# A change to a kernel

A Trainium2 kernel in raw Bass. Each change is traced through the code before it is run; then its result is given, and at the end why.

## The inputs

From the reference program:

~~~python
D_MODEL = 1024
BATCH = 1
SEQ = 256
DEPTH = 1
CHUNK = 64
Q_BLOCK = 128
SB_HEADS = 8
SB_HEAD_DIM = 64
DA_HEADS = 4
DA_HEAD_DIM = 64
SB_WIDTH = SB_HEADS * SB_HEAD_DIM
DA_WIDTH = DA_HEADS * 2 * DA_HEAD_DIM
IN_WIDTH = 3 * SB_WIDTH + 3 * DA_WIDTH
N_BRANCH = 2
ROPE_THETA = 500000.0
ROPE_DIM = DA_HEAD_DIM // 4
D_FF = ((8 * D_MODEL // 3 + 255) // 256) * 256
EPS = 1e-6
NEG_INF = -1e30
DEPTH_2 = 2
N_A = DEPTH_2 // 2
N_B = DEPTH_2 - N_A
RMS_EPS = 1e-6
FOX_HEADS = 16
FOX_HEAD_DIM = D_MODEL // FOX_HEADS
FOX_WIDTH = FOX_HEADS * FOX_HEAD_DIM
MLA_HEADS = 16
MLA_NOPE = 64
MLA_ROPE = 32
MLA_V = 64
KV_RANK = 4 * MLA_V
Q_RANK = 12 * MLA_V
ROPE_THETA_2 = 10000.0
D_FF_2 = ((8 * D_MODEL // 3 + 255) // 256) * 256
_drawn_inputs = setup_inputs
def setup_inputs(seed=0):
    out = dict(first_inputs(seed))
    for name, value in second_inputs(seed + 1).items():
        if name != "x":
            out[name + "_2"] = value
    return out
def setup_inputs(seed=0):
    import zlib
    import numpy as np
    out = dict(_drawn_inputs(seed))
    spreads = {}
    factors = {'g_q': 4.433,
     'g_k': 5.702,
     'lam_q1': 8.0,
     'lam_k2': 2.751,
     'g_sub': 4.644,
     'b_gate': 8.0,
     'g_ffn': 3.568,
     'attn_norm_2': 6.24,
     'ffn_norm_2': 3.477,
     'kv_norm_2': 8.0,
     'ckv_norm_2': 8.0,
     'cq_norm_2': 8.0,
     'final_norm_2': 2.785}
    for name, (base, spread) in spreads.items():
        noise = np.random.default_rng([zlib.crc32(name.encode()), seed]).standard_normal(out[name].shape)
        drawn = base * np.exp(spread * noise) if base else spread * noise
        out[name] = __import__('jax').numpy.asarray(drawn.astype(out[name].dtype))
    for name, factor in factors.items():
        out[name] = (out[name] * factor).astype(out[name].dtype)
    return out
~~~

## The kernel

This version passes the check below. Parts that the changes do not touch are left out, as marked.

~~~python
from contextlib import ExitStack
import numpy as np
import concourse.bass as bass
from concourse import mybir
P = 128
TOK = 256
D = 1024
NC = D // P
DFF = ((8 * D // 3 + 255) // 256) * 256
NG = DFF // 256
SLAB = 1024
SLOTS = 6
# ... lines 13 to 18 stand in the diff
NORMS = 7
LAMBDA_INIT = 0.2
TWO_PI = (6.28125, 0.0019350051879882812, 3.0199157663e-07)
SB, DA, GATE, BRANCH, WOUT, FFN1 = 0, 12, 24, 40, 48, 56
FOX = FFN1 + 6 * NG
FOXO = FOX + 24
FFN2 = FOXO + 8
DQ = FFN2 + 6 * NG
KVA = DQ + 6
G0 = KVA + 3
UK = G0 + 3
UV = UK + 2
GAP = UV + 2
UQ = GAP + 1
MLAO = UQ + 9
FFN3 = MLAO + 8
NSLAB = FFN3 + 6 * NG
V_GAIN = 0
V_BGATE = 64
V_CKV = 80
V_CQ = 82
V_GQ = 88
V_GK = 89
V_GSUB = 90
V_LAM = 91
V_BF = V_LAM + 256
V_WF = V_BF + 16
V_END = V_WF + 128
C_ID = 0
C_ONES = 128
C_PAIR = 256
C_ROT = 384
C_TRI = 512
C_NEG = 640
C_TRIF = 768
C_MCHUNK = 1024
C_MCAUSAL = 1408
C_COS = 1792
C_SIN = 2048
C_COLS = 2304
C_END = 2307
SB_AT = {DA + 3 * c: c for c in range(4)}
DA_AT = {GATE + 1 + 3 * h: h for h in range(4)}
FOX_AT = {FOX + s: k for k, s in enumerate((6, 8, 10, 12, 15, 17, 21, 23))}
MLA_STEPS = "V0 V1 R1 A1 B1 R2 A2 B2 R3 A3 B3".split()
MLA_ROWS = len(MLA_STEPS)
MLA_AT = {2 * k: k for k in range(8)}
MLA_LAST = 14
def trunk(nc, xT_d, slab_d, vec_d, con_d, pos_d, out_d):
    f32, f32r, i32 = mybir.dt.float32, mybir.dt.float32r, mybir.dt.int32
    ALU, ACT = mybir.AluOpType, mybir.ActivationFunctionType
    with ExitStack() as ctx:
        def sb(name, shape, dt=f32):
            return ctx.enter_context(nc.sbuf_tensor(name, shape, dt))
        def sem(name):
            return ctx.enter_context(nc.semaphore(name))
# ... lines 75 to 79 left out
        a_hi, a_lo = a_pair[:, :, 0:TOK], a_pair[:, :, TOK:2 * TOK]
# ... lines 81 to 88 left out
        sq = sb("sq", [P, 2 * TOK])
# ... lines 90 to 92 left out
        sumsq = sb("sumsq", [P, TOK])
# ... lines 94 to 100 left out
        bank = [ctx.enter_context(nc.psum_tensor(f"bank{i}", [P, 512], f32)) for i in range(8)]
        def span(t, a, n):
            return t[:, a:a + n]
# ... lines 104 to 106 left out
        sb_v = span(arena, 2048, 1024).rearrange("p (t n) -> p t n", t=2)
        da_q, da_k = chunks(arena, 3072, 4), chunks(arena, 4096, 4)
        da_v = span(arena, 5120, 1024).rearrange("p (t n) -> p t n", t=2)
        gates = chunks(arena, 6144, 16)
        fox_q, fox_k = chunks(arena, 0, 8), chunks(arena, 2048, 8)
        fox_v = span(arena, 4096, 2048).rearrange("p (t n) -> p t n", t=2)
        mla_q, mla_k = chunks(arena, 0, 16), chunks(arena, 4096, 16)
        mla_v = span(arena, 8192, 2048).rearrange("p (t n) -> p t n", t=2)
        eps_v = span(arena, 8192, TOK)
        k_rope = span(arena, 3840, TOK)
# ... lines 117 to 121 left out
        sp_hi, sp_lo = (span(arena_r, at, 1024).rearrange("p (e n) -> p e n", e=2) for at in (4096, 5120))
        osq_hi, osq_lo = span(arena_r, 4096, TOK), span(arena_r, 5120, TOK)
        tri = span(arena_r, 6144, 2 * P)
        pick = sb("pick", [P, HEADS], f32r)
        decay = span(arena_r, 6144, 384)
# ... lines 127 to 130 left out
        wf = span(vec, V_WF, 128).rearrange("p (k h) -> p k h", h=HEADS)
        wf_split = sb("wf_split", [P, NC, 32], f32r)
        wf_hi, wf_lo = wf_split[:, :, 0:16], wf_split[:, :, 16:32]
        ident = span(con, C_ID, P)
        ones = span(con, C_ONES, P)
        eps = span(con, C_COLS, 1)
# ... lines 137 to 149 left out
        sum_done, r_ready, col_ready = sem("sum_done"), sem("r_ready"), sem("col_ready")
# ... lines 151 to 184 left out
        sq_made, sq_added, sq_first = sem("sq_made"), sem("sq_added"), sem("sq_first")
# ... lines 186 to 191 left out
        def latent(i):
            if i < 6:
                return span(vec, V_CQ + i, 1), cq_hi[:, i, :], cq_lo[:, i, :]
            return span(vec, V_CKV + i - 6, 1), ckv_hi[:, i - 6, :], ckv_lo[:, i - 6, :]
        def lat_bank(i):
            return half((4, 0, 1, 2)[i % 4], 0)
        def gain(m, c):
            return span(vec, V_GAIN + 8 * m + c, 1)
        def half(b, i):
            return bank[b][:, i * TOK:(i + 1) * TOK]
# ... lines 202 to 208 left out
        def soft_bank(g):
            if g < HEADS:
                return bank[4 if g % 2 else 6]
            k = (g - HEADS) // 2
            if g % 2:
                return bank[3 if 2 * k < MLA_ROWS else 4]
            return bank[6]
# ... lines 216 to 220 left out
        def da_pair(side, j):
            return span(arena, (3072, 4096)[side] + 2 * TOK * j, 2 * TOK)
        PAIR_SUMS = ((1, 0), (0, 0), (1, 1), (0, 1))
        def pair_bank(side, j):
            return bank[(1, 0)[side] if j else 3]
# ... lines 226 to 248 left out
        def add_index(m):
            return 7 * m + (6 if m > 4 else 0)
# ... lines 251 to 330 left out
            ffn_loads(FFN3, 1)
            for i, (c, count) in enumerate(OUT_PARTS[:-1]):
                sp.wait_ge(out_ready, i + 1)
                sp.dma_start(out_d[:, c:c + count, :], outT[:, c:c + count, :]).then_inc(out_done, 16)
            sp.wait_ge(out_done, 16 * len(OUT_PARTS))
        @block.tensor
        def _(pe):
            def mm(out, lhsT, rhs, start):
                return nc.tensor.matmul(out, lhsT, rhs, start=start, stop=True, skip_group_check=True)
            def by_weights(slot, col, out, x_hi, x_lo, start):
                hi, lo = w_hi[:, slot, col:col + P], w_lo[:, slot, col:col + P]
                mm(out, hi, x_hi, start)
                mm(out, hi, x_lo, False)
                return mm(out, lo, x_hi, False)
            def by_tokens(hi, lo, out, x_hi, x_lo, start):
                mm(out, x_hi, hi, start)
                mm(out, x_lo, hi, False)
                return mm(out, x_hi, lo, False)
            def first_column_slabs(n, outs, m):
                pe.wait_ge(lo_made, n + len(outs))
                def product(i, k, low):
                    slot, w = (n + i) % SLOTS, slice(k * P, k * P + P)
                    if low:
                        return mm(outs[i], w_hi[:, slot, w], a_lo[:, k, :], False)
                    mm(outs[i], w_hi[:, slot, w], a_hi[:, k, :], k == 0)
                    mm(outs[i], w_lo[:, slot, w], a_hi[:, k, :], False)
                for k in range(NC + 1):
                    if k < NC:
                        pe.wait_ge(ahi_ready, 8 * m + k + 1)
                        product(0, k, False)
                    if k:
                        if len(outs) == 2:
                            product(1, k - 1, False)
                        pe.wait_ge(alo_ready, 8 * m + k)
                        last = [product(i, k - 1, True) for i in range(len(outs))]
                for ins in last:
                    ins.then_inc(slab_done, 1)
            def very_first_slabs():
                for i, ks in ((0, range(0, 4)), (0, range(4, 6)), (1, range(0, 4)), (0, range(6, 8)), (1, range(4, 8))):
                    for k in ks:
                        if k == 0:
                            pe.wait_ge(half_lo[i], 1)
                        if k == 4:
                            pe.wait_ge(lo_made, i + 1)
                        pe.wait_ge(alo_ready, k + 1)
# ... lines 376 to 384 stand in the diff
                last.then_inc(slab_done, 1)
            def row_slab(n, slot, x_hi, x_lo, first, free={}, order=range(NC), between=None):
                pe.wait_ge(lo_made, n + 1)
                for c in order:
                    if c in free:
                        pe.wait_ge(*free[c])
                    if between and c == 2:
                        between()
                    last = by_weights(slot, c * P, acc(c), x_hi, x_lo, first and c % 2 == 0)
                last.then_inc(slab_done, 1)
            def last_rows(n, xs, hi_ready, lo_ready, head=4):
                def ended(c, last):
                    if c in (1, 3, 5):
                        last.then_inc(acc_done, 1)
                s0, s1 = n % SLOTS, (n + 1) % SLOTS
                x_hi, x_lo = xs[1]
                pe.wait_ge(*lo_ready[0])
                pe.wait_ge(lo_made, n + 1)
                for c in range(head):
                    by_weights(s0, c * P, acc(c), *xs[0], False)
                pe.wait_ge(*hi_ready[1])
                pe.wait_ge(lo_made, n + 2)
                for c in range(head):
                    mm(acc(c), w_hi[:, s1, c * P:c * P + P], x_hi, False)
                    mm(acc(c), w_lo[:, s1, c * P:c * P + P], x_hi, False)
                pe.wait_ge(*lo_ready[1])
                for c in range(head):
                    ended(c, mm(acc(c), w_hi[:, s1, c * P:c * P + P], x_lo, False))
                for c in range(head, NC):
                    for j, slot in enumerate((s0, s1)):
                        last = by_weights(slot, c * P, acc(c), *xs[j], False)
                        if c == NC - 1:
                            last.then_inc(slab_done, 1)
# ... lines 418 to 430 stand in the diff
                slot = n % SLOTS
                if c < 4:
                    if J:
                        pe.wait_ge(qk_taken, 4 * J + c - 3)
                    first = J in (0, 4) and c == 0
                    if first and J:
                        first_column_slabs(n, [half(QK_BANK[i], 0) for i in range(2)], m)
                    elif first:
                        very_first_slabs()
                    elif J not in (0, 4) or c != 1:
                        column_slab(n, slot, qk_half(J, c))
                    return
                pe.wait_ge(lo_made, n + 1)
                if J and c == 4:
                    pe.wait_ge(v_taken, J)
                if J == 3 and c == 4:
                    pe.wait_ge(q_factor, 1)
                for k in range(4):
                    w = slice(k * TOK, (k + 1) * TOK)
                    for t in range(2):
                        x = (slice(None), 4 * (c - 4) + k, slice(t * P, t * P + P))
                        last = by_tokens(w_hi[:, slot, w], w_lo[:, slot, w], half(V_BANK, t), a_hi[x], a_lo[x],
                                         c == 4 and k == 0 and t == 0)
                last.then_inc(slab_done, 1)
            def sb_scores(c):
                pe.wait_ge(qk_taken, 8)
                if c:
                    pe.wait_ge(a_exp, 2 * c)
                rows = (slice(0, 64), slice(64, 128))
                for e, r in enumerate(rows):
                    mm(bank[6 + e][:, 0:256], sb_k[r, c, 0:P], sb_q[r, c, :], True)
                for e, r in enumerate(rows):
                    mm(bank[6 + e][:, 256:384], sb_k[r, c, P:TOK], sb_q[r, c, P:TOK], False).then_inc(z_done, 1)
            def sb_between(c):
                if c == 0:
                    pe.wait_ge(tri_made, 1)
                    pe.wait_ge(pad_clear, 2)
                for e in range(2):
                    b = bank[6 + e]
                    pe.wait_ge(sp_low, 2 * c + e + 1)
                    for part in (sp_hi, sp_lo):
                        mm(b[:, 0:384], tri[:, 0:P], part[:, e, 0:384], False)
                    for part in (sp_hi, sp_lo):
                        last = mm(b[:, 128:384], tri[:, P:2 * P], part[:, e, 256:512], False)
                    last.then_inc(incl_done, 1)
# ... lines 476 to 490 left out
            def da_norm_sum(i):
# ... lines 492 to 495 left out
                if side:
                    mm(pair_bank(side, j)[:, :], con[:, C_PAIR:C_PAIR + P], sq[:, :], True).then_inc(pair_sum, 1)
                    return
                pe.wait_ge(k_factor, j + 1)
                for c in range(2):
                    for t in range(2):
                        last = mm(pair_bank(side, j)[:, 4 * c + t:4 * c + t + 3:2], sq[:, c * TOK + t * P:c * TOK + t * P + P],
                                  con[:, C_PAIR:C_PAIR + P:64], True)
                last.then_inc(pair_sum, 1)
            def da_scores(h):
# ... lines 506 to 508 left out
                for e in range(2):
                    r = slice(64 * e, 64 * e + 64)
                    mm(bank[6 + e][:, 0:128], da_q[r, h, 0:P], da_k[r, h, 0:P], True)
                    last = mm(bank[6 + e][:, 128:384], da_q[r, h, P:TOK], da_k[r, h, :], False)
# ... lines 513 to 517 left out
            def da_turn(h):
# ... lines 519 to 521 left out
                turn(soft_p[:, 0, :], bank[0]).then_inc(dt_done, 1)
# ... lines 523 to 555 left out
                if k == 4:
                    pe.wait_ge(uk_taken, 2)
                pe.wait_ge(s_taken, HEADS + 2 * k)
                for g in (2 * k, 2 * k + 1):
                    for out, of_q, of_k in TILES:
                        last = mm(soft_bank(HEADS + g)[:, out], mla_q[:, g, of_q], mla_k[:, g, of_k], out.start == 0)
                    last.then_inc(s_done, 1)
            def turned(g):
                pe.wait_ge(p_ready, g + 1)
                if g:
                    pe.wait_ge(t_taken, g)
                turn(soft_p[:, g % 2, :], bank[7]).then_inc(t_done, 1)
            def outputs(k):
                if k < 8:
                    pe.wait_ge(v_taken, 4 + k // 2 + 1)
                pe.wait_ge(t_taken, 2 * k + 2)
                if k:
                    pe.wait_ge(o_lo, k)
                pair_values(fox_v if k < 8 else mla_v, k % 8, half(5, 0), o_done)
            def attend(n):
                for at, steps in ((SB_AT, {3: sb_values, 0: sb_scores, 2: sb_between}),
                                  (DA_AT, {0: da_scores, 2: da_turn, 3: da_values, 5: da_out_sum})):
                    for lag, step in steps.items():
                        if n - lag in at:
                            step(at[n - lag])
                if n - 3 in FOX_AT:
                    outputs(FOX_AT[n - 3])
                if n in FOX_AT:
                    fox_scores(FOX_AT[n])
                if n - 1 in FOX_AT:
                    turned(2 * FOX_AT[n - 1])
                if n - 2 in FOX_AT:
                    turned(2 * FOX_AT[n - 2] + 1)
            def mla_attend(n):
                if n == MLA_LAST + 2:
                    outputs(15)
                elif n - 3 in MLA_AT and n != MLA_LAST + 3:
                    if n == 3:
                        pe.wait_ge(uv_taken, 2)
                    outputs(8 + MLA_AT[n - 3])
                if n == MLA_LAST + 1:
                    turned(HEADS + 14)
                elif n - 2 in MLA_AT and n != MLA_LAST + 2:
                    turned(HEADS + 2 * MLA_AT[n - 2])
                if n in MLA_AT:
# ... lines 601 to 609 stand in the diff
                last.then_inc(slab_done, 1)
            def ff(p):
                return ff_hi[:, p, :], ff_lo[:, p, :]
            def ffn_round(f, base, i, last=False):
                n, q = base - 1 + 6 * i, 22 * f + 2 * i
                slot = [(base - 1 + c) % SLOTS for c in range(6)]
                for p in range(2):
                    pe.wait_ge(gu_taken, q + p - 1)
                    wide_slab(n + 3 * p, slot[3 * p], bank[4 + 2 * p])
                    pe.wait_ge(ff_made, q + p - 1)
                    if last and p:
                        column_slab(n + 4, slot[4], half(7, 0))
                    else:
                        wide_slab(n + 3 * p + 1, slot[3 * p + 1], bank[5 + 2 * p])
                    if p == 0:
                        pe.wait_ge(fflo_ready, q)
                        row_slab(n + 2, slot[2], *ff(1), False)
                if last:
                    last_rows(n + 5, [ff(0), ff(1)],
                              *([(done, q + 1), (done, q + 2)] for done in (ffhi_ready, fflo_ready)))
                    return
                pe.wait_ge(fflo_ready, q + 1)
                row_slab(n + 5, slot[5], *ff(0), False)
            def ffn(f, base):
                q = 22 * f
# ... lines 635 to 642 stand in the diff
                row_slab(base + 4, (base + 4) % SLOTS, *ff(0), True)
                with pe.Fori(1, NG - 1) as i:
                    ffn_round(f, base, i)
                ffn_round(f, base, NG - 1, last=True)
            def rows_out(base, xs, hi_ready, lo_ready, free={}, head=4):
                for c in range(NC - 2):
                    pe.wait_ge(*lo_ready(c))
                    row_slab(base + c, (base + c) % SLOTS, *xs(c), c == 0, {} if c else free)
                    attend(base + c)
                for n in range(base + NC - 2, base + NC + 2):
                    attend(n)
                last_rows(base + NC - 2, *([of(NC - 2), of(NC - 1)] for of in (xs, hi_ready, lo_ready)), head)
            pe.wait_ge(warm_ready, 1)
            for _ in range(WARM):
                mm(half(7, 0), soft_t[:, 0, 0:P], soft_t[:, 0, 0:TOK], True)
            for J in range(2):
                for c in range(6):
                    n = SB + 6 * J + c
                    qkv_slab(J, c, n, 0)
                    if n == 4:
                        norm_sum(0)
            for J in range(2, 4):
                for c in range(6):
                    n = DA + 6 * (J - 2) + c
                    qkv_slab(J, c, n, 0)
                    if J == 3 and c in (0, 2):
                        da_norm_sum(c // 2)
                    attend(n)
            for c in range(16):
                n = GATE + c
                if c >= 2:
                    pe.wait_ge(g_taken, c - 1)
                else:
                    pe.wait_ge(qk_taken, 16)
                column_slab(n, n % SLOTS, half(GATE_BANK[c % 2], 0))
                if c < 2:
                    da_norm_sum(2 + c)
                attend(n)
            for s in range(8):
                n, (j, side) = BRANCH + s, branch(s)
                if s == 0:
                    pe.wait_ge(sbo_lo, 4)
                    pe.wait_ge(g_taken, 15)
                if s == 1:
                    pe.wait_ge(ds_taken, 4)
                if s == 4:
                    pe.wait_ge(do_lo, 4)
                if s % 4 >= 2:
                    pe.wait_ge(branch_taken, s - 1)
                pe.wait_ge(lo_made, n + 1)
                hi, lo, b = (ob_hi, ob_lo, branch_bank(s)) if side else (oa_hi, oa_lo, branch_bank(s))
                for e in range(2):
                    for k in range(4):
                        last = by_weights(n % SLOTS, k * TOK + e * P, half(b, e), hi[:, k, :], lo[:, k, :], k == 0)
                last.then_inc(slab_done, 1)
                attend(n)
            rows_out(WOUT, lambda c: (b_hi[:, c, :], b_lo[:, c, :]), lambda c: (mhi_ready, c // 2 + 1),
                     lambda c: (mlo_ready, c // 2 + 1), head=2)
            ffn(0, FFN1)
            for J in range(4, 8):
                for c in range(6):
                    n = FOX + 6 * (J - 4) + c
                    qkv_slab(J, c, n, 2)
                    if n == FOX + 1:
                        pe.wait_ge(wf_ready, 1)
                        for k in range(NC):
                            mm(bank[7][0:32, TOK:2 * TOK], wf_split[:, k, :], a_hi[:, k, :], k == 0)
                            last = mm(bank[7][0:32, TOK:2 * TOK], wf_split[:, k, :], a_lo[:, k, :], False)
                        last.then_inc(f_raw, 1)
                    if n == FOX + 2:
                        norm_sum(2)
                    if n == FOX + 4:
                        pe.wait_ge(f_turned, 1)
                        for t in range(2):
                            last = nc.tensor.transpose(bank[7][:, 32 * t:32 * t + 32],
                                                       tmp[0:32, 0, t * P:(t + 1) * P], ident[0:32, 0:32])
                        last.then_inc(f_done, 1)
                    if n == FOX + 5:
                        pe.wait_ge(f_ready, 1)
                        out = bank[7][0:16, 256:512]
                        mm(bank[7][0:16, 128:256], forget[:, 64:80], con[:, C_TRIF:C_TRIF + P], True)
                        mm(out, forget[:, 64:80], con[:, C_TRIF:C_TRIF + TOK], True)
                        mm(out[:, P:TOK], forget[:, 80:96], con[:, C_TRIF:C_TRIF + P], False).then_inc(c_done, 1)
                    attend(n)
            rows_out(FOXO, lambda c: (fo_hi[:, c, :], fo_lo[:, c, :]), lambda c: (o_hi, c + 1),
                     lambda c: (o_lo, c + 1), free={0: (qk_taken, 32), 6: (v_taken, 8)})
            ffn(1, FFN2)
            for i in range(9):
                n = DQ + i
                if i >= 4:
                    pe.wait_ge(latlo_ready, i - 3)
# ... lines 734 to 744 stand in the diff
                    mm(half(7, 0), ones, sumsq[:, :], True).then_inc(latsum_done, 1)
            def keys_slab(e):
                m, banks = UK + e, kv_banks(e)
                if e:
                    pe.wait_ge(rope_ready, 2)
                else:
                    pe.wait_ge(latlo_ready, 8)
                pe.wait_ge(lo_made, m + 1)
                for k in range(2):
                    for c in range(4):
                        last = by_weights(m % SLOTS, 512 * k + P * c, half(banks[c // 2], c % 2),
                                          ckv_hi[:, k, :], ckv_lo[:, k, :], k == 0 and c % 2 == 0)
                last.then_inc(slab_done, 1)
            def values_slab(e):
                m, banks = UV + e - 2, kv_banks(e)
                pe.wait_ge(uk_taken, e - 1)
                if e == 3:
                    pe.wait_ge(uq_nope, 2)
                pe.wait_ge(lo_made, m + 1)
                for k in range(2):
                    for t in range(2):
                        w, x = slice(512 * k, 512 * k + 512), (slice(None), k, slice(t * P, t * P + P))
                        last = by_tokens(w_hi[:, m % SLOTS, w], w_lo[:, m % SLOTS, w],
                                         bank[banks[t]][:, :], ckv_hi[x], ckv_lo[x], k == 0)
                last.then_inc(slab_done, e - 1)
            def uq_step(step):
                n, out, pair = uq_slab(step), uq_bank(step), 2 * int(step[1]) + (step[0] == "B")
                if step == "R0":
                    pe.wait_ge(latlo_ready, 6)
                elif step[0] == "R":
                    pe.wait_ge(uk_taken, 2)
                    pe.wait_ge(uq_rotated, int(step[1]))
                elif pair < 2:
                    pe.wait_ge(ff_made, 22 * 2)
                elif pair < 5:
                    pe.wait_ge(uv_taken, (1, 1, 2)[pair - 2])
                else:
                    pe.wait_ge(uq_nope, 2 * pair - 4)
                pe.wait_ge(lo_made, n + 1)
                for b in range(6):
                    last = by_weights(n % SLOTS, b * P, out, cq_hi[:, b, :], cq_lo[:, b, :], b == 0)
                last.then_inc(slab_done, 1)
            uq_step("R0")
            pe.wait_ge(sq_added, add_index(5))
            pe.wait_ge(latr_ready, 1)
            mm(half(7, 0), ones, sumsq[:, :], True).then_inc(latsum_done, 1)
# ... lines 791 to 800 left out
            for c in range(NC):
                pe.wait_ge(o_lo, 8 + c + 1)
                n, hi, lo = MLAO + c, mo_hi[:, c, :], mo_lo[:, c, :]
                if c == 0:
                    row_slab(n, n % SLOTS, hi, lo, True, {0: (uq_nope, 12), 2: (uq_nope, 14), 4: (uq_nope, 16),
                                                          6: (s_taken, HEADS + 12)}, (0, 1, 2, 3, 6, 7, 4, 5))
                elif c < NC - 1:
                    row_slab(n, n % SLOTS, hi, lo, False,
                             between=(lambda: turned(HEADS + 15)) if MLA_ROWS + c == MLA_LAST + 2 else None)
                else:
                    pe.wait_ge(lo_made, n + 1)
                    for out in range(NC):
                        last = by_weights(n % SLOTS, out * P, acc(out), hi, lo, False)
# ... lines 814 to 819 left out
            for i, pair in enumerate((sumsq[:, :], sq[:, 0:TOK])):
                pe.wait_ge(fin_added, i + 1)
                mm(half(7, 0), ones, pair, i == 0)
            pe.wait_ge(pool_added, 1)
            mm(half(7, 0), ones, sq[:, TOK:2 * TOK], False)
            for c in (6, 7):
                pe.wait_ge(fin_squared, c + 1)
                last = mm(half(7, 0), ones, squared[:, c, :], False)
            last.then_inc(sum_done, 1)
        @block.scalar
        def _(act):
# ... lines 831 to 835 left out
            def split_hi(n, slot, turn):
                act.wait_ge(loaded[slot], 16 * (turn + 1))
                nc.scalar.activation(w_hi[:, slot, :], stage[:, slot, :], ACT.Copy).then_inc(hi_made, 1)
            def next_hi(n):
                m = n + SLOTS
                if m < NSLAB:
                    act.wait_ge(slab_done, n + 1)
                    act.wait_ge(loaded[m % SLOTS], 16 * (m // SLOTS + 1))
                    if m in UQ_STEP:
# ... lines 845 to 848 left out
                        hi, raw = uq_packed(w_hi, step), uq_raw(step)
                    else:
                        cols = (slice(None), m % SLOTS, slice(0, 8 if m == GAP else SLAB))
                        hi, raw = w_hi[cols], stage[cols]
                    nc.scalar.activation(hi, raw, ACT.Copy).then_inc(hi_made, 1)
            def inverse_rms(out, sums, count):
                chain(nc.scalar.activation(out, sums, ACT.Ln, scale=1.0 / count, bias=eps[0:out.shape[0], :]))
# ... lines 856 to 862 left out
            def square(x, index):
                if index >= 2:
                    act.wait_ge(sq_added, index - 1)
                nc.scalar.activation(sq[:, (index % 2) * TOK:(index % 2 + 1) * TOK], x, ACT.Square
                                     ).then_inc(sq_made, 1)
            def squares(m, chunks_):
                for c in chunks_:
                    if c == 0:
                        nc.scalar.activation(sumsq[:, :], xT[:, c, :], ACT.Square).then_inc(sq_first, 1)
                    else:
                        square(xT[:, c, :], add_index(m) + c - 1)
            def norm_start(m):
                for c in range(NC):
                    act.wait_ge(x_ready, 8 * (m - 1) + c + 1)
                    nc.scalar.activation(a_hi[:, c, :], xT[:, c, :], ACT.Copy, scale=gain(m, c)
                                         ).then_inc(ahi_ready, 1)
                    squares(m, (c,))
            def norm_end(m):
                act.wait_ge(sum_done, m + 1)
# ... lines 882 to 890 left out
            def latent_split(i):
                raw, (g, hi, _) = lat_bank(i), latent(i)
# ... lines 893 to 895 left out
                if i in (0, 6):
                    nc.scalar.activation(sumsq[:, :], raw, ACT.Square).then_inc(sq_first, 1)
                else:
                    square(raw, add_index(5) - 6 + (i - 1 if i < 6 else 5))
                nc.scalar.activation(hi, raw, ACT.Copy, scale=g).then_inc(lathi_ready, 1)
            def sb_log(c):
                for e in range(2):
                    act.wait_ge(z_done, 2 * c + e + 1)
                    t = soft_s[:, e, :]
                    chain(nc.scalar.activation(t, bank[6 + e][:, 0:384], ACT.Abs))
# ... lines 906 to 912 left out
            def sb_exp(c):
                for e in range(2):
                    act.wait_ge(incl_done, 2 * c + e + 1)
                    nc.scalar.activation(soft_t[:, e, :], bank[6 + e][:, 0:384], ACT.Exp).then_inc(a_exp, 1)
# ... lines 917 to 928 left out
            def da_turned(h):
                act.wait_ge(dt_done, h + 1)
                nc.scalar.activation(soft_t[:, h % 2, :], bank[0][:, 0:384], ACT.Copy).then_inc(dt_taken, 1)
# ... lines 932 to 953 left out
            def turned(g):
                act.wait_ge(t_done, g + 1)
                nc.scalar.activation(soft_t[:, g % 2, :], bank[7][:, 0:384], ACT.Copy).then_inc(t_taken, 1)
# ... lines 957 to 1027 left out
            def ffn_round(f, base, i, last=False):
                for c in range(5 if last else 6):
                    n, slot, q, p = base - 1 + 6 * i + c, (base - 1 + c) % SLOTS, 22 * f + 2 * i + c // 3, c // 3
# ... lines 1031 to 1040 left out
                    if not last or n + SLOTS < NSLAB:
                        act.wait_ge(slab_done, n + 1)
                        split_hi(n + SLOTS, slot, i + (base - 1 + c) // SLOTS + 1)
# ... lines 1044 to 1059 left out
            def x_hi(c):
                nc.scalar.activation(a_hi[:, c, :], xT[:, c, :], ACT.Copy, scale=gain(0, c)).then_inc(ahi_ready, 1)
# ... lines 1062 to 1080 left out
            def pair_squares(i):
                side, j = PAIR_SUMS[i]
                act.wait_ge(qk_taken, 16 if j else 12)
                nc.scalar.activation(sq[:, :], da_pair(side, j), ACT.Square).then_inc(pair_sq, 1)
# ... lines 1085 to 1110 left out
            def gates_out(c):
                act.wait_ge(g_taken, c + 2)
                for i in (c, c + 1):
                    nc.scalar.activation(gates[:, i, :], gates[:, i, :], ACT.Sigmoid, bias=span(vec, V_BGATE + i, 1)
# ... lines 1115 to 1143 left out
            for n in range(FOX, FOXO):
# ... lines 1145 to 1152 left out
                if n == FOX + 5:
                    act.wait_ge(c_done, 1)
                    act.wait_ge(pick_ready, 4)
                    for r in (0, 64):
                        last = nc.scalar.activation(decay[r:r + 16, :], bank[7][0:16, 128:512], ACT.Copy)
# ... lines 1158 to 1186 left out
            def values_out(e):
                act.wait_ge(slab_done, UV + e - 1)
                act.wait_ge(latcol_ready, 1)
                for t in range(2):
                    last = nc.scalar.activation(mla_v[:, t, 512 * (e - 2):512 * (e - 1)],
                                                bank[kv_banks(e)[t]][:, :], ACT.Copy, scale=r_col[:, t:t + 1])
# ... lines 1193 to 1237 left out
        def _(dve):
# ... lines 1239 to 1247 left out
            def minus_hi(out, a, hi):
                return nc.vector.tensor_tensor(out, a, hi.bitcast(f32), ALU.subtract)
            def split_lo(n, slot):
                dve.wait_ge(hi_made, n + 1)
                minus_hi(w_lo[:, slot, :], stage[:, slot, :], w_hi[:, slot, :]).then_inc(lo_made, 1)
# ... lines 1253 to 1263 left out
            def scaled_lo(out, x, g, hi):
                return nc.vector.scalar_tensor_tensor(out, x, g, hi.bitcast(f32), ALU.mult, ALU.subtract)
# ... lines 1266 to 1273 left out
            def norm_start(m, last_slab):
                def low(c):
                    dve.wait_ge(ahi_ready, 8 * m + c + 1)
                    scaled_lo(a_lo[:, c, :], xT[:, c, :], gain(m, c), a_hi[:, c, :]).then_inc(alo_ready, 1)
# ... lines 1278 to 1305 left out
            def sb_softplus(c):
                for e in range(2):
                    dve.wait_ge(z_log, 2 * c + e + 1)
                    chain(nc.vector.scalar_tensor_tensor(soft_p[:, e, :], bank[6 + e][:, 0:384], 0.0,
# ... lines 1310 to 1324 left out
            def da_max(h):
# ... lines 1326 to 1328 left out
                for e in range(2):
                    for t, cols in enumerate(TILES):
                        last = masked_max(2 * e + t, bank[6 + e], C_MCHUNK, soft_s[:, e, :], cols)
# ... lines 1332 to 1378 left out
            def out_low(k):
                hi, lo = (fo_hi, fo_lo) if k < 8 else (mo_hi, mo_lo)
                dve.wait_ge(o_hi, k + 1)
                minus_hi(lo[:, k % 8, :], half(5, 0), hi[:, k % 8, :]).then_inc(o_lo, 1)
# ... lines 1383 to 1506 left out
            def x_lo(c):
                dve.wait_ge(ahi_ready, c + 1)
                scaled_lo(a_lo[:, c, :], xT[:, c, :], gain(0, c), a_hi[:, c, :]).then_inc(alo_ready, 1)
# ... lines 1510 to 1515 left out
            def lambdas():
                dve.wait_ge(in_vec, 16)
                for e in range(2):
                    q, k = (span(vec, V_LAM + 128 * e + 64 * i, 64) for i in range(2))
# ... lines 1520 to 1523 left out
                nc.vector.tensor_scalar(g_sub, span(vec, V_GSUB, 1), 1.0 - LAMBDA_INIT, None, ALU.mult)
# ... lines 1525 to 1543 left out
            chain(nc.vector.tensor_scalar(g_k, span(vec, V_GK, 1), 0.125, None, ALU.mult))
# ... lines 1545 to 1561 left out
            def rotated(side, j):
# ... lines 1563 to 1565 left out
                else:
                    dve.wait_ge(pair_sq, 2 * j + 2)
                    last = nc.vector.scalar_tensor_tensor(x, x, span(vec, V_GQ, 1), table(C_COS), ALU.mult, ALU.mult)
# ... lines 1569 to 1606 left out
            for s in range(8):
# ... lines 1608 to 1615 left out
                times(gated, bank[branch_bank(s)][:, :].rearrange("p (c t) -> p c t", t=TOK), gated
# ... lines 1617 to 1639 left out
            for n in range(FOX, FOXO):
# ... lines 1641 to 1647 left out
                if n == FOX + 4:
                    dve.wait_ge(f_raw, 1)
                    column(3)
                    times(tmp[0:32, 0, :], bank[7][0:32, TOK:2 * TOK], rB[0:32, :]).then_inc(f_turned, 1)
                if n == FOX + 5:
                    dve.wait_ge(f_done, 1)
                    for part in range(2):
                        for t in range(2):
                            out = forget[:, 16 * t:16 * t + 16]
                            last = nc.vector.tensor_tensor(
                                out, bank[7][:, 32 * t + 16 * part:32 * t + 16 * part + 16],
                                out if part else span(vec, V_BF, 16), ALU.add)
# ... lines 1660 to 1668 left out
                if n == FOX + 5:
                    dve.wait_ge(chi_ready, 1)
                    for a in (0, 64):
                        minus_hi(decay[a + 32:a + 48, :], bank[7][0:16, 128:512], decay[0:16, :]
# ... lines 1673 to 1683 left out
            for i in range(9):
# ... lines 1685 to 1688 left out
                if i == 2:
                    dve.wait_ge(sum_done, 5)
                    nc.vector.tensor_scalar(eps_v, half(7, 0), EPS / D, EPS * EPS, ALU.mult, ALU.add
                                            ).then_inc(epsv_ready, 1)
                for j in {0: (), 1: (0, 1), 8: ()}.get(i, (i,)):
                    g, hi, lo = latent(j)
                    dve.wait_ge(lathi_ready, j + 1)
                    scaled_lo(lo, lat_bank(j), g, hi).then_inc(latlo_ready, 1)
# ... lines 1697 to 1700 left out
                if i == 8:
                    b = lat_bank(8)
# ... lines 1703 to 1710 left out
            def keys_out(e):
                dve.wait_ge(latr_ready, 2)
                dve.wait_ge(slab_done, UK + e + 1)
                for c in (0, 2):
                    src = bank[kv_banks(e)[c // 2]]
# ... lines 1716 to 1753 left out
            def add_squares(c, out):
                dve.wait_ge(fin_squared, c + 2)
                nc.vector.tensor_tensor(out, squared[:, c, :], squared[:, c + 1, :], ALU.add).then_inc(fin_added, 1)
            for c in range(NC):
                residual(6, c, NSLAB - 1)
                if c == 3:
                    add_squares(0, sumsq[:, :])
                if c == 5:
                    add_squares(2, sq[:, 0:TOK])
# ... lines 1763 to 1767 left out
            dve.wait_ge(r_ready, 7)
            for c, count in OUT_PARTS:
                times(outT[:, c:c + count, :], gained[:, c:c + count, :],
                      rB[:, :].unsqueeze(1).to_broadcast([P, count, TOK])).then_inc(out_ready, 1)
        @block.gpsimd
        def _(pool):
            def below(t):
                t = t.rearrange("p (b t) -> p b t", b=3)[:, 0:3:2, :]
                return nc.gpsimd.affine_select(out=t, in_=t, compare_op=ALU.is_gt, fill=0.0, base=0,
                                               pattern=[[0, 2], [1, P]], channel_multiplier=-1)
            def add_squares(start, count, first):
                pool.wait_ge(sq_first, first)
                for i in range(start, start + count):
                    pool.wait_ge(sq_made, i + 1)
                    if i:
                        pool.wait_ge(sq_added, i)
                    nc.gpsimd.tensor_tensor(sumsq[:, :], sumsq[:, :], sq[:, (i % 2) * TOK:(i % 2 + 1) * TOK],
                                            ALU.add).then_inc(sq_added, 1)
            nc.gpsimd.memset(soft_t[:, 0, 0:TOK], 0.0).then_inc(warm_ready, 1)
            add_squares(0, 7, 1)
            nc.gpsimd.memset(tmp[:, 0:4, :], 0.0).then_inc(swap_clear, 1)
            nc.gpsimd.memset(g_swapped, 0.0).then_inc(g_clear, 1)
            for part in (sp_hi, sp_lo):
                nc.gpsimd.memset(part[:, :, 384:512].bitcast(f32), 0.0).then_inc(pad_clear, 1)
            for c in range(4):
                for e in range(2):
                    pool.wait_ge(a_exp, 2 * c + e + 1)
                    below(soft_t[:, e, :]).then_inc(a_masked, 1)
            for h in range(4):
                pool.wait_ge(osq_made, h + 1)
                if h == 0:
                    pool.wait_ge(pair_sum, 4)
                nc.gpsimd.tensor_tensor(sq[:, 0:TOK], o_raw[:, h % 2, :], o_raw[:, h % 2, :], ALU.mult).then_inc(osq_full, 1)
                pool.wait_ge(osq_full, h + 1)
                pool.wait_ge(do_taken, h + 1)
                nc.gpsimd.tensor_tensor(osq_lo, sq[:, 0:TOK], osq_hi.bitcast(f32), ALU.subtract).then_inc(osq_low, 1)
            for m in range(1, 5):
                add_squares(add_index(m), 7, m + 1)
                if m == 1:
                    pool.wait_ge(slab_done, WOUT + NC)
                    nc.gpsimd.memset(decay[:, :].bitcast(f32), 0.0)
                    nc.gpsimd.memset(pick[:, :].bitcast(f32), 0.0).then_inc(pick_clear, 1)
                    pool.wait_ge(pick_clear, 1)
                    for a in range(0, P, 32):
                        nc.gpsimd.tensor_copy(pick[a:a + 16, :], ident[a:a + 16, a:a + 16]).then_inc(pick_ready, 1)
# ... lines 1813 to 1819 stand in the diff
    con = np.zeros((P, C_END), np.float32)
    p, f = np.arange(P)[:, None], np.arange(P)[None, :]
    con[:, C_ID:C_ID + P] = p == f
    con[:, C_ONES:C_ONES + P] = 1
    con[:, C_PAIR:C_PAIR + P] = p // 64 == f // 64
    half = ROPE_DIM // 2
    for m in range(P):
        if m % 64 < half:
            con[m + half, C_ROT + m] = -1
        elif m % 64 < ROPE_DIM:
            con[m - half, C_ROT + m] = 1
    con[:, C_TRI:C_TRI + P] = -1.0 * (p >= f)
    con[:, C_NEG:C_NEG + P] = -1
    con[:, C_TRIF:C_TRIF + P] = -8.0 * (p <= f)
    con[:, C_TRIF + P:C_TRIF + TOK] = -8
    for at, seen in ((C_MCHUNK, f // 64 <= p // 64), (C_MCAUSAL, f <= p)):
        for b in (0, 2):
            con[:, at + b * P:at + (b + 1) * P] = np.where(seen, 0, -1e30)
    inv = np.float32(500000.0) ** (-np.arange(0, ROPE_DIM, 2, dtype=np.float32) / np.float32(ROPE_DIM))
    ang = (np.arange(TOK, dtype=np.float32)[None, :] * inv[:, None]).astype(np.float32)
    con[:, C_COS:C_COS + TOK] = 1
    for m in range(P):
        if m % 64 < ROPE_DIM:
            con[m, C_COS:C_COS + TOK] = np.cos(ang[m % half])
            con[m, C_SIN:C_SIN + TOK] = np.sin(ang[m % half])
    con[:, C_COLS] = EPS
    inv = np.float32(10000.0) ** (-np.arange(0, 16, dtype=np.float32) * np.float32(2.0) / np.float32(32))
    con[64:, C_COLS + 1] = np.tile(inv, 4)
    con[64:, C_COLS + 2] = np.repeat([1, 1, -1, 1], 16)
    return con
def _slabs(a):
    def blocks(w, k, n):
        return w.reshape(k, P, n).transpose(1, 0, 2).reshape(P, k * n)
    def cols(w, n0):
        return blocks(w[:, n0:n0 + P], 8, P)
    def qkv(w, at, width, j):
        q, k, v = at + 256 * j, at + width + 256 * j, at + 2 * width + 256 * j
        yield from (cols(w, q), cols(w, q + P), cols(w, k), cols(w, k + P))
        yield from (blocks(w[512 * e:512 * e + 512, v:v + 256], 4, 256) for e in range(2))
    def rows(w):
        return [w[P * c:P * c + P] for c in range(NC)]
    def ffn(gate, up, down):
        for i in range(NG):
            for p in range(2):
                yield from (cols(gate, 256 * i + P * p), cols(up, 256 * i + P * p))
# ... lines 1865 to 1921 left out
~~~

## The check

Each version is built for the chip and then run in the instruction-level simulator with its race detector on. The run must end, and the outputs must be finite and agree with the reference within bounds. A version can fail by a data race, a semaphore race, a deadlock, NaN or inf, wrong values, a read of memory that it has not written, or a refusal by the build. The simulator fills memory that was never written with NaN and refuses most reads of bytes that still belong to an earlier tile.

## Change 1, to the kernel above

~~~diff
--- before.py
+++ after.py
@@ -13,6 +13,7 @@
 LAG = 2
 HALF = SLAB // 2
 WARM = 6
+SUM_AT = 2
 EPS = 1e-6
 ROPE_DIM = 16
 HEADS = 16
@@ -376,9 +377,11 @@
                         last = by_weights(i, k * P, half(QK_BANK[i], 0), a_hi[:, k, :], a_lo[:, k, :], k == 0)
                     if ks[-1] == 7:
                         last.then_inc(slab_done, 1)
-            def column_slab(n, slot, out, hi=a_hi, lo=a_lo, kv=False):
+            def column_slab(n, slot, out, hi=a_hi, lo=a_lo, kv=False, sums=None):
                 pe.wait_ge(lo_made, n + 1)
                 for k in range(NC):
+                    if sums and k == SUM_AT:
+                        norm_sum(sums)
                     if kv:
                         pe.wait_ge(blo_ready, k + 1)
                     last = by_weights(slot, k * P, out, hi[:, k, :], lo[:, k, :], k == 0)
@@ -418,13 +421,6 @@
                     ended(c, last)
             def norm_sum(m):
                 pe.wait_ge(in_con, 16)
-                if m == 5:
-                    last = add_index(m) + 6
-                    pe.wait_ge(sq_added, last)
-                    mm(half(7, 0), ones, sumsq[:, :], True)
-                    pe.wait_ge(sq_made, last + 1)
-                    mm(half(7, 0), ones, span(sq, last % 2 * TOK, TOK), False).then_inc(sum_done, 1)
-                    return
                 pe.wait_ge(sq_added, add_index(m) + 7)
                 mm(half(7, 0), ones, sumsq[:, :], True).then_inc(sum_done, 1)
             def qkv_slab(J, c, n, m):
@@ -601,9 +597,11 @@
                     mla_scores(MLA_AT[n])
                 if n - 2 in MLA_AT and n != MLA_LAST + 2:
                     turned(HEADS + 2 * MLA_AT[n - 2] + 1)
-            def wide_slab(n, slot, out):
+            def wide_slab(n, slot, out, sums=None):
                 pe.wait_ge(lo_made, n + 1)
                 for k in range(NC):
+                    if sums and k == SUM_AT:
+                        norm_sum(sums)
                     w = slice(k * P, k * P + P)
                     mm(out[:, :], w_hi[:, slot, w], a_pair[:, k, :], k == 0)
                     last = mm(out[:, 0:TOK], w_lo[:, slot, w], a_hi[:, k, :], False)
@@ -635,8 +633,9 @@
                 if f:
                     pe.wait_ge(ff_made, q)
                 first_column_slabs(base, [half(4, 0), half(5, 0)], 2 * f + 1)
-                norm_sum(2 * f + 1)
-                wide_slab(base + 2, (base + 2) % SLOTS, bank[6])
+                if f == 0:
+                    norm_sum(1)
+                wide_slab(base + 2, (base + 2) % SLOTS, bank[6], 2 * f + 1 if f else None)
                 pe.wait_ge(r_ready, 2 * f + 2)
                 wide_slab(base + 3, (base + 3) % SLOTS, bank[7])
                 pe.wait_ge(fflo_ready, q + 1)
@@ -734,11 +733,9 @@
                 if i == 0:
                     first_column_slabs(n, [lat_bank(0), lat_bank(1)], 4)
                 elif 2 <= i < 6:
-                    column_slab(n, n % SLOTS, lat_bank(i))
+                    column_slab(n, n % SLOTS, lat_bank(i), sums=4 if i == 2 else None)
                 elif i >= 6:
                     column_slab(n, n % SLOTS, lat_bank(i), b_hi, b_lo, kv=i == 6)
-                if i == 1:
-                    norm_sum(4)
                 if i == 6:
                     pe.wait_ge(sq_added, add_index(5) - 1)
                     pe.wait_ge(epsv_ready, 1)
@@ -1813,7 +1810,7 @@
                         pool.wait_ge(pick_ready, a // 32 + 1)
             add_squares(add_index(5) - 6, 5, 6)
             add_squares(add_index(5) - 1, 1, 7)
-            add_squares(add_index(5), 6, 8)
+            add_squares(add_index(5), 7, 8)
             pool.wait_ge(fin_squared, 6)
             nc.gpsimd.tensor_tensor(sq[:, TOK:2 * TOK], squared[:, 4, :], squared[:, 5, :], ALU.add).then_inc(pool_added, 1)
 def _constants():
~~~

### Trace

1. The hunks in order.
 - `SUM_AT = 2` is a new constant.
 - `column_slab` gains `sums` and calls `norm_sum(sums)` before the products of k = 2. This touches bank 7 half 0, `sumsq`, `sq_added` and `sum_done`.
 - `norm_sum` loses its m == 5 branch, with the wait on `sq_made` and the PE read of `sq`.
 - `wide_slab` gains the same `sums`.
 - `ffn` keeps `norm_sum(1)` ahead of the slab for f = 0 and moves sums 3 and 5 inside slab base+2 (bank 6).
 - The latent loop moves `norm_sum(4)` from after i == 1 into the slab of i == 2 (bank 1 half 0).
 - Pool's `add_squares(add_index(5), 6, 8)` becomes count 7.

2. Names and truth values. `sums` takes 3, 4, 5 or None. All three numbers are truthy, and 0 is never passed. `norm_sum` and `wide_slab` are closures of one function and are defined before the first emitted call, so each name resolves. Other callers leave the default, None. `norm_sum` is emitted once per call, because k == 2 occurs once.

3. Counts of `sq_added`. `add_index(m)` is 7m, plus 6 above m = 4.
 - m = 0..4 give starts 0, 7, 14, 21, 28, and Pool reaches 35 after m = 4.
 - The latents add indices 35..39 and 40, reaching 41.
 - `add_index(5)` is 41. The new call adds 41..47 and ends at 48.
 - The general wait for m = 5 is `add_index(m) + 7`, which is 48. They match.
 - For m = 3 the wait is 28, and for m = 4 it is 35, as before.
 - `sq_first` for m = 5 is its eighth increment: five from m = 0..4, two from the latents, then this one.

4. Does ACT supply index 47? `squares(5, ...)` calls `square(xT[:, c, :], add_index(m) + c - 1)`; c = 1 gives 41 and c = 7 gives 47. `square` waits `sq_added` >= index-1, so index 47 needs 46, which follows the add of 45. Pool's trip 47 waits `sq_made` 48 and `sq_added` 47. No circle appears there. The sum is complete: chunk 0 is in `sumsq` directly and chunks 1..7 are in seven adds. The old form gave chunk 7 its own matmul, so the new single matmul misses nothing and counts nothing twice.

5. The removed PE read of `sq` half 1. Who overwrites that half next? Pool writes `sq[:, TOK:2 * TOK]` after `fin_squared` 6. Its own read in trip 47 precedes `sq_added` 48, which PE awaits before sum 5. The final residuals feeding `fin_squared` come after the whole third FFN. The DVE writes into `sumsq` and `sq[:, 0:TOK]` also come after `fin_squared`. Those writes are therefore ordered through the PE sum, not through Pool program order alone.

6. Moving the read of `sumsq` later: can its next writer arrive too early? For m = 4 that writer is ACT in `latent_split(0)`, whose waits (lines 893 to 895) are left out. A test from PE's side is possible. Between the old place of `norm_sum(4)` and the new one, PE emits only `lo_made` waiting and the products k = 0, 1. The sole increment of `column_slab` is on its last matmul, after the sum. The two `slab_done` increments of `first_column_slabs` preceded the sum in the passing version too. A writer ordered by a PE event after the old sum is thus still ordered after the new one. The same argument holds for sums 3 and 5, since `wide_slab` increments only at its end.

7. Waits now passed before the sum. Previously `pe.wait_ge(sq_added, ...)` stood ahead of slab base+2's first matmuls on bank 6. Did those rely on it? For f = 2, bank 6 last held scores g = 30. `turned(30)` waits `p_ready` 31, which belongs to that head's finished softmax, and it precedes the output rows on PE. Row slab MLAO also waits `uq_nope` 16. For f = 1 the last bank 6 head is g = 14, and `turned(14)` waits `p_ready` 15. The softmax lines themselves are left out, but PE consumes their result. Bank 6 needs nothing from `sq_added`.

8. Operands of the early products. Base+2, k = 0 and 1 read `a_pair`. `first_column_slabs` has already waited `alo_ready` up to 8m+8, so all chunks are written. For DQ+2 the reads are `a_hi` and `a_lo`, under the same wait with m = 4. Bank 1 half 0 is `lat_bank(2)`, whose prior contents are the FFN accumulators. The residual must have taken them before x and `a_hi` exist, and those chunks were awaited through `alo_ready` 40.

9. PSUM flags. The sum has start=True into bank 7 and clears that bank's bits only. The interrupted groups live in bank 6 and bank 1, in other zero regions, as the Trainium skill's PSUM page defines a region by bank and quadrants. Their k = 2 products still accumulate. Is a group open in bank 7 then? Slab base+3 writes bank 7 only after `pe.wait_ge(r_ready, 2 * f + 2)`, which is 4 or 6, behind the reader of the sum. In the latent part, bank 7 is rewritten only after `epsv_ready`.

10. A cycle through the new order. Sum 4 now comes after `lo_made` DQ+3.
 - DVE waits `sum_done` 5 at i == 2. The last round of `ffn(1)` on ACT splits n+6 for c = 0..4, which is DQ-1..DQ+3, so slab DQ+2 has its high part well before. DVE's matching low part precedes its wait on `sum_done` 5 as far as the printed shape shows; its lines are left out.
 - DVE at i == 1 needs `lathi_ready` 2, from slabs 0 and 1. PE needs nothing back from it until `latlo_ready` 1 at i == 4. If ACT holds latent 0 for sum 4, PE still reaches the sum.

11. The same question for base+2 of f = 1, 2. `lo_made` base+3 must not depend on `sum_done`. Slab base+2 is six after output row slab 4, and its `slab_done` comes in the row loop before `last_rows`. On ACT `next_hi` waits only `slab_done` and the load. Whether ACT or DVE places that split ahead of its own `sum_done` wait is in lines left out. The slabs freed by `last_rows` itself are base+4 and base+5, which are not needed here. Slot pressure therefore gives no reason for base+2 to be late. ACT's printed `norm_start` contains no split, so no split is inserted between squares.

12. Weighing. Counts, sums, bank regions and buffer reuse close on printed lines. The riskiest new access is the late PE read of `sumsq` for m = 4, closed by the single `last.then_inc(slab_done, 1)` at the slab's end. What remains is a possible deadlock if a split of base+2 sits behind `sum_done` in unseen lines. The row loop makes that unlikely. The forecast is a pass.

Verdict before the run: it passes the check (chance of passing: 86 in 100).

### Result

The version passed the check.

## Why change 1 passed

A near version deadlocked:

~~~text
DeadlockException: Deadlock detected!
simulate(): machine quiescent with 39 timeline(s) still parked — deadlock:
  core 0 I-5291: parked on SemWait { wait: SyncWait { sync_type: semaphore, id: 232, ant_name: Some("sq_added"), wait_mode: sem_ge_imm, wait_value: Some(48), wait_reg: None }, receive_overhead_ns: 29 }
  core 0 I-7077: parked on SemWait { wait: SyncWait { sync_type: semaphore, id: 128, ant_name: Some("sum_done"), wait_mode: sem_ge_imm, wait_value: Some(6), wait_reg: None }, receive_overhead_ns: 8 }
~~~

From that version to this one:

~~~diff
--- before.py
+++ after.py
@@ -1811,5 +1811,5 @@
             add_squares(add_index(5) - 6, 5, 6)
             add_squares(add_index(5) - 1, 1, 7)
-            add_squares(add_index(5), 6, 8)
+            add_squares(add_index(5), 7, 8)
             pool.wait_ge(fin_squared, 6)
             nc.gpsimd.tensor_tensor(sq[:, TOK:2 * TOK], squared[:, 4, :], squared[:, 5, :], ALU.add).then_inc(pool_added, 1)
~~~

The easiest place to break was the agreement between PE's new single wait and Pool's number of adds. `norm_sum` lost its m == 5 branch, so it now waits for `add_index(m) + 7`, which is 41 + 7 = 48, and reads `sumsq` alone. ACT squares chunk 0 into `sumsq` and chunks 1 to 7 into `sq` as indices 41 to 47. `add_squares(add_index(5), 7, 8)` adds all seven, and its last increment brings `sq_added` to exactly 48. The matmul therefore sees every chunk.

The near version kept `add_squares(add_index(5), 6, 8)`. Its last add is index 46, so `sq_added` stops at 47. The message shows I-5291 parked on `sq_added` at 48, which is likely PE's wait in `norm_sum(5)`. The sixth `sum_done` increment hangs on the matmul behind it. I-7077, parked on `sum_done` at 6, is likely ACT's `act.wait_ge(sum_done, m + 1)` for m = 5. The code and the message together give the rule: a `sem_ge` wait needs a value that the increments can reach.

On a chip. No chip run of this version is shown, and a pass in the simulator leaves that open.

The trace in hindsight. The forecast was right. Step 3 decided it, with step 4 for the squares. Recounted: starts 0, 7, 14, 21, 28, then 35 and 40, then 41, ending at 48.

Step 7 is false in "it precedes the output rows on PE". With `MLA_ROWS` 11, `turned(30)` belongs to n = 15, which by the condition for `turned(HEADS+15)` is row c = 4, amid those rows and still before the third FFN.

Step 11 is false for f = 2 in "in the row loop before `last_rows`": the MLAO loop ends with inline `by_weights`.

Step 12 credits the slab's `slab_done`. That is incomplete, since the writer's waits are unprinted and `sum_done` may be what holds it. Steps 6, 7, 10 and 11 leaned partly on omitted lines. The pass settles their deadlock and race doubts in the simulator only.

To carry over. When a special case that split a sum between two engines is folded into the general path, recount the producer's increments and the elements it adds against the general wait's value.
